# A change to a kernel

A Trainium2 kernel in Tile. Each change is traced through the code before it is run; then its result is given, and at the end why.

## The inputs

From the reference program:

~~~python
D_MODEL = 1024
BATCH = 1
SEQ = 1024
DEPTH = 1
PLE_DIM = 256
D_FF = 2816
EPS = 1e-6
GLA_HEADS = 4
GLA_DK = 128
GLA_DV = 256
GLA_LOWRANK = 16
GLA_TAU = 16.0
GLA_CHUNK = 64
DSA_HEADS = 8
DSA_LATENT = 128
IDX_HEADS = 8
IDX_DIM = 64
TOPK_MAX = 256
Q_BLOCK = 128
REL_BUCKETS = 32
REL_MAX_DIST = 128
IN_SIZES = (
    GLA_HEADS * GLA_DK,
    GLA_HEADS * GLA_DK,
    GLA_HEADS * GLA_DV,
    GLA_HEADS * GLA_DV,
    GLA_LOWRANK,
    DSA_HEADS * DSA_LATENT,
    DSA_LATENT,
    IDX_HEADS * IDX_DIM,
    IDX_DIM,
    IDX_HEADS,
    2 * D_MODEL,
)
D_IN = sum(IN_SIZES)
kernel_name = "gla_dsa_parallel_hybrid_macaron"
_drawn_inputs = setup_inputs
def setup_inputs(seed: int = 0) -> dict:
    key = jax.random.key(seed)
    ks = jax.random.split(key, 24)
    L, D, F = DEPTH, D_MODEL, D_FF
    def dense(k, shape, fan_in):
        return jax.random.normal(k, shape, jnp.float32) * (fan_in ** -0.5)
    def gain(k, shape):
        return 1.0 + 0.05 * jax.random.normal(k, shape, jnp.float32)
    return {
        "x": jax.random.normal(ks[0], (BATCH, SEQ, D), jnp.float32),
        "p": jax.random.normal(ks[1], (DEPTH, BATCH, SEQ, PLE_DIM), jnp.float32),
        "ffn1_norm": gain(ks[2], (L, D)),
        "ffn1_w_in": dense(ks[3], (L, D, 2 * F), D),
        "ffn1_w_out": dense(ks[4], (L, F, D), F),
        "mix_norm": gain(ks[5], (L, D)),
        "mix_w_in": dense(ks[6], (L, D, D_IN), D),
        "gla_alpha_w": dense(ks[7], (L, GLA_LOWRANK, GLA_HEADS * GLA_DK), GLA_LOWRANK),
        "gla_alpha_b": 0.1 * jax.random.normal(ks[8], (L, GLA_HEADS * GLA_DK), jnp.float32),
        "gla_out_norm": gain(ks[9], (L, GLA_HEADS * GLA_DV)),
        "gla_w_out": dense(ks[10], (L, GLA_HEADS * GLA_DV, D), GLA_HEADS * GLA_DV),
        "ckv_norm": gain(ks[11], (L, DSA_LATENT)),
        "dsa_w_out": dense(ks[12], (L, DSA_HEADS * DSA_LATENT, D), DSA_HEADS * DSA_LATENT),
        "rel_bias": 0.5 * jax.random.normal(ks[13], (REL_BUCKETS, DSA_HEADS), jnp.float32),
        "mix_w_out": dense(ks[14], (L, D, D), D),
        "ffn2_norm": gain(ks[15], (L, D)),
        "ffn2_w_in": dense(ks[16], (L, D, 2 * F), D),
        "ffn2_w_out": dense(ks[17], (L, F, D), F),
        "ple_norm": gain(ks[18], (L, D)),
        "ple_w_gate": dense(ks[19], (L, D, D), D),
        "ple_w_proj": dense(ks[20], (L, PLE_DIM, D), PLE_DIM),
        "final_norm": gain(ks[21], (D,)),
    }
def setup_inputs(seed=0):
    import zlib
    import numpy as np
    out = dict(_drawn_inputs(seed))
    spreads = {}
    factors = {'gla_alpha_b': 4.714,
     'gla_out_norm': 11.206,
     'ckv_norm': 8.0,
     'ffn2_norm': 3.299,
     'ple_norm': 55.328}
    for name, (base, spread) in spreads.items():
        noise = np.random.default_rng([zlib.crc32(name.encode()), seed]).standard_normal(out[name].shape)
        drawn = base * np.exp(spread * noise) if base else spread * noise
        out[name] = __import__('jax').numpy.asarray(drawn.astype(out[name].dtype))
    for name, factor in factors.items():
        out[name] = (out[name] * factor).astype(out[name].dtype)
    return out
~~~

## The kernel

This version passes the check below. Parts that the changes do not touch are left out, as marked.

~~~python
import collections
import math
from contextlib import ExitStack
import numpy as np
import concourse.bass as bass
import concourse.tile as tile
from concourse import mybir
F32 = mybir.dt.float32
FR = mybir.dt.float32r
U8 = mybir.dt.uint8
I32 = mybir.dt.int32
AF = mybir.ActivationFunctionType
ALU = mybir.AluOpType
AX = mybir.AxisListType
NOSYNC = mybir.DependencyInfo(mybir.DependencyClass.NoSync, mybir.DependencyReason.DATA)
PSUM = bass.MemoryType.PSUM
DRAM = bass.MemoryType.DRAM
P = 128
T = 1024
KD = 8
NF = 22
KP = KD // 2
FP = NF // 2
WINDOWS = ((0, 4), (4, 8), (8, 11))
ORDER = (0, 1, 2, 3, 4, 5, 6, 7)
AHEAD = 4
EPS = 1e-6
TOPK_PACE = 7.0
LAT_SHARE = 0.99
H = 4
LEVELS = (1, 2, 4, 8, 16, 32, 64)
AH = 8
SCALE = 128.0 ** -0.5
LOW31 = 2 ** 31 - 1
TINY = 2.0 ** -126
SIGNED = 6
TOPK_ROUND = 5.0
FUTURE = -2.0e38
NEG = -1.0e30
SEVEN = (1, 5, 6, 3, 7, 2, 4)
BLOCKS = ((1, 1), (1, 2), (2, 1), (2, 2))
BANK = {1: 0, 6: 0, 7: 0, 4: 0, 5: 1, 3: 1, 2: 2}
G1, GM, G2, GP, GF, GO = (8 * i for i in range(6))
GAB, GCK, NG = 48, 52, 53
MISC, IQ, DKV, GQ, GK, GV, DQ, GR, GT = 0, 1, 5, 6, 10, 14, 22, 30, 38
def F(ap):
    return ap.bitcast(F32)
class Layer:
    def __init__(self, tc, a):
        self.tc, self.nc, self.a = tc, tc.nc, a
        self.pe = None
        self.te, self.ve, self.ac, self.pl = (_InOrder(tc, getattr(tc.nc, e)) for e in ("tensor", "vector", "scalar", "gpsimd"))
    def pool(self, name, bufs=1, side=None, space=None):
        kw = {}
        if space is not None:
            kw["space"] = space
        if space is not DRAM:
            kw["reuse_waits"] = "tile"
        if side is not None:
            kw["side"] = side
        cm = self.tc.tile_pool(name=name, bufs=bufs, **kw)
        return cm
    def unit(self, pool, tag, name, dtype=F32, bufs=None, shape=(P, T)):
        kw = {} if bufs is None else {"bufs": bufs}
        return pool.tile(list(shape), dtype, tag=tag, name=name, **kw)
    def banks(self, **tags):
        if self.pe is not None:
            self.pe.close()
        self.pe = ExitStack()
        self.pp = self.pe.enter_context(self.pool("ps" + "".join(tags), space=PSUM))
        self.tags = tags
        self.turn = {"d": 0, "s": 0}
    def psum(self, shape, dtype, tag=None, name=None):
        if tag in self.tags:
            return self.pp.tile(shape, dtype, tag=tag, name=name, bufs=self.tags[tag])
        more = {"d": "e", "s": "t"}[tag]
        own = {"d": 2, "s": 1}[tag]
        n = own + self.tags.get(more, 0)
        i = self.turn[tag]
        self.turn[tag] = (i + 1) % n
        if i < own:
            return self.pg.tile(shape, dtype, tag=tag, name=name, bufs=own)
        return self.pp.tile(shape, dtype, tag=more, name=name, bufs=self.tags[more])
    def raw(self, src, kt, small=None):
        if small is not None:
            raw = small.tile([P, kt * P], F32, tag="m", name="wr")
        else:
            raw = self.wp.tile([P, kt * P], F32, tag="wr", name="wr", bufs=4)
        self.nc.sync.dma_start(raw, src)
        return raw
    def weight(self, src, kt, small=None, ac=None, eng=None, raw=None):
        nc = self.nc
        if raw is None:
            raw = self.raw(src, kt, small)
        if small is not None:
            wh, wl = (small.tile([P, kt * P], FR, tag="m", name=n) for n in ("wh", "wl"))
        else:
            wh, wl = (self.wp.tile([P, kt * P], FR, tag="w", name=n, bufs=5) for n in ("wh", "wl"))
        (ac or nc.scalar).activation(wh, raw, AF.Copy)
        (eng or self.weng).tensor_tensor(wl, raw, F(wh), op=ALU.subtract)
        return wh, wl
    def dense(self, src, kt, xs, w=None, halves=(0, 1), te=None, mid=None, order=None):
        te = te or self.nc.tensor
        wh, wl = w or self.weight(src, kt)
        ps = {h: self.psum([P, 512], F32, tag="d", name="pd") for h in halves}
        for i, k in enumerate(order or range(kt)):
            self.column(te, ps, (wh, wl), k, xs[k], i == 0, i == kt - 1)
            if mid is not None and i == kt - 3:
                next(mid, None)
        return [(slice(h * 512, h * 512 + 512), ps[h]) for h in halves]
    def column(self, te, ps, w, k, x, first, last):
        (wh, wl), (xh, xl) = w, x
        ks = slice(k * P, (k + 1) * P)
        for ww, moving in ((wh, (xh, xl)), (wl, (xh,))):
            for h in ps:
                for v in moving:
                    te.matmul(ps[h], ww[:, ks], v[:, h * 512:h * 512 + 512],
                              start=first and ww is wh and v is xh, stop=last and ww is wl)
    def split(self, src, pool, tag, gain=None, ac=None, eng=None):
        ac, eng = ac or self.nc.scalar, eng or self.nc.vector
        xh = pool.tile([P, T], FR, tag=tag, name="xh")
        xl = pool.tile([P, T], FR, tag=tag, name="xl")
        if gain is None:
            ac.activation(xh, src, AF.Copy)
            eng.tensor_tensor(xl, src, F(xh), op=ALU.subtract)
        else:
            g = self.gains[:, gain:gain + 1]
            ac.activation(xh, src, AF.Copy, scale=g)
            eng.scalar_tensor_tensor(xl, src, g, F(xh), op0=ALU.mult, op1=ALU.subtract)
        return xh, xl
    def rfactor(self, ss, n, out, direct=True, c0=0, c1=8):
        for _ in self.rsteps(ss, n, out, self.nc.tensor, direct, c0, c1):
            pass
    def rsteps(self, ss, n, out, te, direct=True, c0=0, c1=8):
        nc = self.nc
        nb = c1 - c0
        r = self.rp.tile([P, 8], F32, tag="r8", name="r8", bufs=2)[:, :nb]
# ... lines 138 to 155 left out
        rt = self.rp.tile([P, P], F32, tag="rt", name="rt", bufs=1)
        nc.vector.tensor_copy(rt[:nb, :], pt[:nb, :P])
        row = self.dr.tile([nb, P], F32, name="d_r")
        nc.sync.dma_start(row, rt[:nb, :])
        w = row[:, :]
        nc.sync.dma_start(out[:, c0 * P:c1 * P], bass.AP(w.tensor, w.offset, [[0, P], [1, nb * P]]))
    def products(self, a, w, plain):
        jobs = [_Job(a[w + "i"][f], KP, f < plain) for f in range(NF)]
        for wi, (k0, k1) in enumerate(WINDOWS):
            jobs += [_Job(a[f"{w}o{wi}"][n], k1 - k0) for n in range(KP)]
        return jobs
    def start(self, jobs):
        self.jobs = jobs
        self.loaded, self.ready, self.todo = 0, [], collections.defaultdict(list)
        self.next = (0, 0)
        self.load7()
    def load7(self):
        if self.loaded < len(self.jobs):
            j = self.jobs[self.loaded]
            self.loaded += 1
            for r, row in enumerate(((2, 1), (1, 1))):
                t = self.wp.tile([P, 1024], F32, tag="wr", name="wr", bufs=4)
                self.nc.sync.dma_start(t[:, :2 * j.n], j.src[r])
                for c in range(2):
                    j.blk[row[0], c + 1] = t[:, c * j.n:(c + 1) * j.n]
            j.w = {1: j.blk[1, 1], 2: j.blk[1, 2], 4: j.blk[2, 2], 7: j.blk[2, 1]}
    def sums7(self, job, step, eng=None):
        if job >= len(self.jobs):
            return
        j = self.jobs[job]
        p, x, y, op = (
            (5, (2, 1), (2, 2), ALU.add), (6, 5, (1, 1), ALU.subtract),
            (3, (1, 2), 6, ALU.subtract), (7, (1, 1), (2, 1), ALU.subtract))[step]
        x, y = (j.blk[v] if isinstance(v, tuple) else j.w[v] for v in (x, y))
        if p != 7:
            j.w[p] = self.wsp.tile([P, 512], F32, tag="ws", name="ws")[:, :j.n]
        (eng or self.pl).tensor_tensor(j.w[p], x, y, op=op)
    def headrest(self, src, n):
        w = self.wp.tile([P, 2, 512], FR, tag="w", name="w", bufs=5)
        self.ac.activation(w[:, 0, :n], src, AF.Copy)
        self.ve.tensor_tensor(w[:, 1, :n], src, F(w[:, 0, :n]), op=ALU.subtract)
        return w
    def split7(self):
        job, q = self.next
        if job < len(self.jobs):
            j = self.jobs[job]
            self.ready.append(self.headrest(j.blk[BLOCKS[q]] if j.plain else j.w[SEVEN[q]], j.n))
            self.next = (job, q + 1) if q < (3 if j.plain else 6) else (job + 1, 0)
    def seven(self, job):
        j, ps = self.jobs[job], {}
        for q, p in enumerate(SEVEN):
            at = BANK[p]
            new = at not in ps
            if new:
                ps[at] = self.psum([P, 512], F32, tag="d", name="pd")
            w = self.ready.pop(0)
            for i in range(j.n // P):
                x = j.ops[p][i]
                for ww, half in ((0, 0), (0, 1), (1, 0)):
                    self.te.matmul(ps[at], w[:, ww, i * P:(i + 1) * P], x[:, half * 512:half * 512 + 512],
                                   start=new and i == 0 and ww == 0 and half == 0,
                                   stop=(i + 1) * P == j.n and ww == 1, skip_group_check=True)
            j.done(p, ps[at])
            self.split7()
            if q < 4:
                self.sums7(job + 1, q, self.ve if job in self.crowded else None)
            if q == 3:
                self.load7()
            for f in self.todo.pop((job, q), []):
                f()
            yield q
    def later(self, job, q, f):
        self.todo[job + q // 7, q % 7].append(f)
    def head(self, src, pool, tag, gain=None):
        o = pool.tile([P, T], FR, tag=tag, name="xo")
        if gain is None:
            self.ac.activation(o[:, :512], src, AF.Copy)
        else:
            self.ac.activation(o[:, :512], src, AF.Copy, scale=gain)
        return o
    def rest(self, o, src, gain=None):
        if gain is None:
            self.ve.tensor_tensor(o[:, 512:], src, F(o[:, :512]), op=ALU.subtract)
        else:
            self.ve.scalar_tensor_tensor(o[:, 512:], src, gain, F(o[:, :512]), op0=ALU.mult, op1=ALU.subtract)
    def part(self, src, pool, tag):
        o = self.head(src, pool, tag)
        self.rest(o, src)
        return o
    def ffn(self, x, square, R, rs, gain2, d, keep, pool, hp, xa, follow, beside=None):
        nc = self.nc
        plain = sum(j.plain for j in self.jobs)
        lo, hi = slice(0, 512), slice(512, 1024)
        self.crowded = (NF - 1, NF)
        place = x.place
        def m(name="m"):
            return pool.tile([P, 512], F32, tag="m", name=name)
        if plain:
            for _ in range(4):
                self.split7()
            for j in range(KD):
                x.tile(j)
            for j in range(KD):
                square(j, x.hs[j])
            self.split7()
            self.split7()
            self.load7()
            x.sums(5)
# ... lines 264 to 268 left out
        H = [None] * KD
        hid, ts, sp = d["hid"], d["ts"], d["sp"]
        def source(p, j):
            t, h = {1: (hid[2 * j], lo), 2: (hid[2 * j + 1], lo), 3: (hid[2 * j + 1], hi), 5: (ts[2 * j], lo),
                    4: (ts[2 * j], hi), 6: (ts[2 * j + 1], lo), 7: (ts[2 * j + 1], hi)}[p]
            return t[:, h]
        def feed(wi):
# ... lines 276 to 278 left out
            def ask():
                while todo and len(asked) < 6:
                    p, i = todo.pop(0)
                    t = None
                    if wi or p not in (5, 6):
                        t = m("b")
                        nc.sync.dma_start(t, source(p, k0 + i))
                    asked.append((t, p, i))
            ask()
            yield 0
            for c in range(n):
                ask()
                t, p, i = asked.pop(0)
                if t is None:
                    pl, tag = place(p)
                    ops[wi][p][i] = o = pl.tile([P, T], FR, tag=tag, name="xo")
# ... lines 295 to 298 left out
        def bring(n):
            for j in (2 * n, 2 * n + 1):
                H[j] = hp.tile([P, T], F32, tag="h", name="hr")
                nc.sync.dma_start(H[j], (keep or self.a["xT"])[j])
        us = {}
        def sums(f):
            b1, b2 = us.pop(f - 1), us.pop(f)
            def apart(p, src):
                if f < 2 * WINDOWS[0][1]:
                    xh, xl = (pool.tile([P, 512], FR, tag="m", name="m") for _ in range(2))
                    self.ac.activation(xh, src, AF.Copy)
                    self.ve.tensor_tensor(xl, src, F(xh), op=ALU.subtract)
                    for h, t in ((lo, xh), (hi, xl)):
                        nc.sync.dma_start(sp[f - 1 + p - 5][:, h], F(t))
            ta, tb = (hp.tile([P, T], F32, tag="h", name="ts") for _ in range(2))
            self.later(f + 1, 2, lambda: (
                self.ve.tensor_tensor(ta[:, lo], b1[:, hi], b1[:, lo], op=ALU.subtract),
                self.pl.tensor_tensor(tb[:, hi], b2[:, hi], b1[:, hi], op=ALU.subtract)))
            self.later(f + 1, 4, lambda: self.ve.tensor_tensor(tb[:, lo], b2[:, hi], ta[:, lo], op=ALU.subtract))
            self.later(f + 1, 5, lambda: (
                self.pl.tensor_tensor(ta[:, hi], b2[:, lo], tb[:, lo], op=ALU.subtract),
                nc.sync.dma_start(ts[f - 1], ta), nc.sync.dma_start(ts[f], tb)))
            self.later(f + 1, 3, lambda: apart(5, ta[:, lo]))
            self.later(f + 1, 5, lambda: apart(6, tb[:, lo]))
        def hidden(f):
            g = pool.tile([P, T], F32, tag="t", name="g")
            u = us[f] = hp.tile([P, T], F32, tag="h", name="u")
            tt = self.ve.tensor_tensor
            def times_r(t, h):
                (self.ve if f in self.crowded else self.pl).tensor_tensor(t, t, R[:, h], op=ALU.mult)
            def final(A):
                self.ve.scalar_tensor_tensor(u[:, lo], A, 0.5, g[:, lo], op0=ALU.mult, op1=ALU.mult)
                nc.sync.dma_start(hid[f], u)
                if f % 2:
                    sums(f)
            def done(p, ps):
                if p in (1, 5, 6):
                    t, h = {1: (g, lo), 5: (u, hi), 6: (g, hi)}[p]
                    self.ac.activation(t[:, h], ps, AF.Copy)
                elif p == 7:
                    tt(u[:, hi], u[:, hi], ps, op=ALU.add)
                    self.ac.activation(g[:, hi], g[:, hi], AF.Silu)
                    times_r(g[:, hi], hi)
                elif p == 4:
                    self.ve.scalar_tensor_tensor(u[:, hi], u[:, hi], 0.5, g[:, hi], op0=ALU.mult, op1=ALU.mult)
                    self.ac.activation(g[:, lo], g[:, lo], AF.Silu)
                    times_r(g[:, lo], lo)
                    self.later(f + 1, 1, lambda: final(ps))
                else:
                    h = lo if p == 2 else hi
                    tt(g[:, h], g[:, h], ps, op=ALU.add)
                    tt(g[:, h], g[:, h], R[:, h], op=ALU.mult)
            return done
        def added(n, begin):
            def done(p, ps):
                i, h = {1: (0, lo), 5: (1, hi), 6: (0, hi), 3: (0, hi), 7: (1, hi), 2: (0, lo), 4: (1, lo)}[p]
                if begin and p == 1:
                    for x in (2 * n, 2 * n + 1):
                        H[x] = hp.tile([P, T], F32, tag="h", name="hr")
                t = H[2 * n + i][:, h]
                if begin and p in (1, 5, 6, 4):
                    self.ac.activation(t, ps, AF.Copy)
                else:
                    self.ve.tensor_tensor(t, t, ps, op=ALU.add)
            return done
        def late(x, h):
            t = m()
            nc.sync.dma_start(t, (keep or self.a["xT"])[x][:, h])
            self.later(NF + 2, 2 * x + (h is hi), lambda: self.ve.tensor_tensor(H[x][:, h], H[x][:, h], t, op=ALU.add))
        for f in range(plain, NF):
            self.jobs[f].ops = x.xs
        for wi in range(len(WINDOWS)):
            for n in range(KP):
                j = self.jobs[NF + wi * KP + n]
                j.ops, j.done = ops[wi], added(n, wi == 0 and n == 0)
        pps, ws = [], []
        def matmuls(f, kp, i, a, h, first, last):
            w, o, ps = ws[f][2 * a + i], x.alone[2 * kp + i, h], pps[f][a, h]
            ks = slice(kp * P, (kp + 1) * P)
            for ww, v in ((0, 0), (0, 512), (1, 0)):
                self.te.matmul(ps, w[:, ww, ks], o[:, v:v + 512], start=first and ww == 0 and v == 0,
                               stop=last and ww == 1)
        def evacuate(f):
            g = pool.tile([P, T], F32, tag="t", name="g")
            u = us[f] = (pool.tile([P, T], F32, tag="t", name="u") if f + 1 < plain else
                         hp.tile([P, T], F32, tag="h", name="u"))
            for a, t in enumerate((g, u)):
                for h in (lo, hi):
                    self.ve.tensor_tensor(t[:, h], pps[f][a, h.start], R[:, h], op=ALU.mult)
            self.ac.activation(g, g, AF.Silu)
            self.ve.scalar_tensor_tensor(u, u, 0.5, g, op0=ALU.mult, op1=ALU.mult)
            nc.sync.dma_start(hid[f], u)
            if f % 2:
                sums(f)
        if plain:
            pps.append({(a, h): self.psum([P, 512], F32, tag="d", name="pd") for a in range(2) for h in (0, 512)})
            ws.append([self.ready.pop(0) for _ in BLOCKS])
            for kp in range(KP):
                for a, i in ((a, i) for a in range(2) for i in range(2)) if kp == KP - 1 else \
                        ((a, i) for i in range(2) for a in range(2)):
                    for h in (0, 512):
                        matmuls(0, kp, i, a, h, kp == 0 and i == 0, kp == KP - 1 and i == 1)
            pps.append({})
            ws.append([self.ready.pop(0) for _ in BLOCKS])
            for a, h in ((0, 0), (0, 512), (1, 0), (1, 512)):
                if (a, h) == (1, 0):
                    next(rs, None)
                elif (a, h) == (0, 512):
                    next(rs)
                    x.sums(6)
                elif (a, h) == (1, 512):
                    evacuate(0)
                pps[1][a, h] = self.psum([P, 512], F32, tag="d", name="pd")
                for kp in range(KP):
                    for i in range(2):
                        matmuls(1, kp, i, a, h, kp == 0 and i == 0, kp == KP - 1 and i == 1)
            self.sums7(plain, 0, self.ve)
            self.split7()
            self.sums7(plain, 1, self.ve)
            self.sums7(plain, 2, self.ve)
            self.split7()
            self.split7()
            x.sums(7)
            self.sums7(plain, 3, self.ve)
            self.split7()
            self.later(plain, 1, lambda: evacuate(1))
        else:
            for q in (1, 2):
                self.later(plain, q, lambda: next(rs, None))
        self.later(plain, 0, lambda: x.sums(4))
        for q in (1, 2):
            self.later(plain, q, lambda q=q: x.rests(4, (2 * q - 2, 2 * q - 1)))
        feeds, made, turn = None, 0, 0
        follow, raws, xn = list(follow), [], None
        for job in range(plain, len(self.jobs)):
            if job < NF:
                self.jobs[job].done = hidden(job)
            out = job - NF
            last = job == len(self.jobs) - 1
            if out + 1 in (0, KP, 2 * KP):
                wi = (out + 1) // KP
                made, turn = 0, 0
                total, freed = 7 * (WINDOWS[wi][1] - WINDOWS[wi][0]), self.jobs[job].n // P
            if out == 2 * KP:
                square, Rn, rsn = self.squares(pool)
                xn = [None] * KD
            def take(*js):
                for j in js:
                    xn[j] = self.split(H[j], xa, "x", gain2 + j, self.ac, self.ve)
            for q in self.seven(job):
                if feeds is not None and out + 1 not in (-1, KP - 1, 2 * KP - 1):
                    turn += 1
                    while made < min(total, -(-total * turn // 13), freed * turn):
                        made = next(feeds)
                    if made == total:
                        feeds = None
                if out + 2 in (0, KP, 2 * KP) and q == 5:
                    feeds = feed((out + 2) // KP)
                    next(feeds)
                if 0 <= out < KP - 1 and q == 2:
                    bring(out + 1)
                if out == 1 and q in (3, 5):
                    for h in (lo, hi):
                        late(q // 4, h)
                if out > 2 * KP and q in (2, 4):
                    j = 2 * (out - 2 * KP - 1) + (q == 4)
                    square(j, H[j])
                    if j < 2:
                        take(j)
                if last:
                    if q < len(follow):
                        raws.append(self.raw(follow[q], KD))
# ... lines 471 to 478 left out
    def squares(self, tpool):
        ss = self.unit(self.rp, "ss", "ss", bufs=1)
        R = self.unit(self.rp, "R", "R", bufs=1)
        def square(j, h, tpool=tpool):
            if j == 0:
                self.ac.activation(ss, h, AF.Square)
            else:
                sq = self.unit(tpool, "t", "sq")
                self.ac.activation(sq, h, AF.Square)
                self.ve.tensor_tensor(ss, ss, sq, op=ALU.add)
        return square, R, self.rsteps(ss, T, R, self.te)
    def run(self):
# ... lines 491 to 498 left out
        for nm, n in (("h", 8), ("q", 4), ("k", 4), ("v", 8), ("sgr", 8), ("dq", 8), ("gate", 16),
                      ("og", 16), ("od", 16), ("hid", NF), ("h2", KD)):
            d[nm] = [dr.tile([P, T], F32, name=f"d_{nm}{i}") for i in range(n)]
        d["sp"] = [dr.tile([P, T], F32, name=f"d_sp{i}") for i in range(2 * KP)]
        d["ts"] = [dr.tile([P, T], F32, name=f"d_ts{i}") for i in range(NF)]
        d["dkv"] = dr.tile([P, T], F32, name="d_dkv")
        d["bias"] = dr.tile([P, AH, 256], F32, name="d_bias")
        d["rel"] = dr.tile([AH, 384], F32, name="d_rel")
# ... lines 507 to 510 left out
        xp = ex.enter_context(self.pool("x", bufs=16, side="right"))
        ef = ExitStack()
        hp = _Tagged(ef.enter_context(self.pool("h1")), {"h": 8})
        fp = self.wsp = _Tagged(ef.enter_context(self.pool("f1")), {"xb": 12, "t": 3, "m": 7, "ws": 3})
        self.gains = cp.tile([P, NG], F32, name="gains")
        nc.sync.dma_start(self.gains, a["gains"])
        self.first = []
# ... lines 518 to 524 left out
        self.ident = cp.tile([P, P], F32, name="ident")
        nc.sync.dma_start(self.ident, a["consts"][:, 0:128])
        self.ones = cp.tile([P, P], F32, name="ones")
        nc.vector.memset(self.ones, 1.0)
        self.mhalf = cp.tile([P, 16], F32, name="mhalf")
        nc.vector.memset(self.mhalf, -0.5)
        x = _Operands(self, hs, G1, True, lambda p: (xp, "x") if p < 5 else (fp, "xb"))
        hs, xs, R, rs = self.ffn(x, *self.squares(fp), GM, d, None, fp, hp, xp, (a["wm"][MISC], a["wm"][IQ]))
        for j in range(KD):
            nc.sync.dma_start(d["h"][j], hs[j])
# ... lines 535 to 539 left out
        mv = em.enter_context(self.pool("mv"))
        self.mixer_in(xs, (R, rs), d, mk, mv)
        self.banks(qk=3, pv=1, t=1)
        ea = ExitStack()
        at = ea.enter_context(self.pool("at"))
        gates = self.project([(GT + i, d["gate"][i], AF.Sigmoid) for i in range(16)], xs, R, mv)
        self.weave(self.latent(d, mk, at), gates, LAT_SHARE)
        ea.close()
# ... lines 548 to 552 left out
        ex = ExitStack()
        xp = ex.enter_context(self.pool("x2", bufs=16, side="right"))
        ey = ExitStack()
        yp = ey.enter_context(self.pool("y", bufs=16))
        hp = _Tagged(ey.enter_context(self.pool("h2")), {"h": 8})
        em = ExitStack()
        mg = _Tagged(em.enter_context(self.pool("mg")), {"t": 3})
        hs = [None] * KD
        fp = None
        x = _Operands(self, hs, G2, False, lambda p: (yp, "x") if p in (1, 2, 3, 5) else (fp, "xb"))
        square, R, rs = self.squares(mg)
        last = self.mixer_out(d, mg, xp, yp, hp, x, square)
        em.close()
        ex.close()
        ef = ExitStack()
        fp = self.wsp = _Tagged(ef.enter_context(self.pool("f2")), {"xb": 12, "t": 3, "m": 7, "ws": 3})
        self.start(self.products(a, "w2", 0))
        self.load7()
        self.sums7(0, 0, self.ve)
        self.split7()
        self.sums7(0, 1, self.ve)
        self.split7()
        x.sums(6, range(3))
        self.sums7(0, 2, self.ve)
        self.split7()
        x.sums(7, range(3))
        last()
        square(KD - 1, hs[KD - 1], fp)
        x.sums(6, (3,))
        x.tile(KD - 1)
        self.sums7(0, 3, self.ve)
        self.split7()
        x.sums(7, (3,))
        pxs = []
        def embedding():
            for j in range(2):
                pj = self.unit(fp, "t", "pj")
                nc.sync.dma_start(pj, a["pT"][j])
                pxs.append(self.split(pj, fp, "xb"))
        hs, xs, R, rs = self.ffn(x, square, R, rs, GP, d, d["h2"], fp, hp, yp, (a["wpg"][0], a["wpg"][1]), embedding)
        ss = self.unit(fp, "xb", "ss")
        Rf = self.unit(fp, "xb", "Rf")
        for half in range(2):
            cs = slice(half * 512, half * 512 + 512)
            def gate(n):
                return self.dense(a["wpg"][n], KD, xs, halves=(half,))[0][1]
            def proj(n, te=None):
                return self.dense(None, 2, pxs, w=self.weight(a["wpp"][n], 2, fp), halves=(half,), te=te)[0][1]
            done = []
            if half == 0:
                ws = [self.first.pop(0) for _ in range(2)]
                pgs = [{0: self.psum([P, 512], F32, tag="d", name="pd")} for _ in ws]
                for i, k in enumerate(ORDER[:6]):
                    self.column(self.te, pgs[0], ws[0], k, xs[k], i == 0, False)
                pps = [proj(0, self.te)]
                for i, k in enumerate(ORDER[:6]):
                    self.column(self.te, pgs[1], ws[1], k, xs[k], i == 0, False)
                pps.append(proj(1, self.te))
                for n in range(2):
                    for k in ORDER[6:]:
                        self.column(self.te, pgs[n], ws[n], k, xs[k], False, k == ORDER[-1])
                next(rs)
                pps.append(proj(2, self.te))
                pgs.append({0: self.dense(a["wpg"][2], KD, xs, halves=(0,), te=self.te, mid=rs)[0][1]})
                done = [(pp, pg[0]) for pp, pg in zip(pps, pgs)]
            for n in range(KD):
                pg, pp = done.pop(0)[::-1] if done else (gate(n), proj(n))
                t = self.unit(fp, "t", "t1")
                g, y = t[:, :512], t[:, 512:]
# ... lines 622 to 641 left out
        es.close()
    def weave(self, first, second, share):
        c1 = c2 = 0.0
        while True:
# ... lines 646 to 655 left out
        for _ in second:
            pass
    def mixer_in(self, xs, R, d, mk, mv):
        nc, a = self.nc, self.a
        wm = a["wm"]
        R, rs = R
        cm = mk.tile([P, P], F32, name="cm")
        nc.sync.dma_start(cm, a["consts"][:, 256:384])
        self.m1 = mk.tile([P, 256], F32, name="m1")
# ... lines 665 to 669 left out
        def proj(i, **kw):
            return self.dense(wm[i], KD, xs, **kw)
        first = [proj(MISC, te=self.te, w=self.first.pop(0), order=ORDER)]
        next(rs)
        first.append(proj(IQ, te=self.te, w=self.first.pop(0), mid=rs))
        self.weng = nc.vector
        self.misc = misc = mi.tile([P, T], F32, name="misc")
        for hs, pm in first[0]:
            nc.vector.tensor_tensor(misc[:, hs], pm, R[:, hs], op=ALU.mult)
        zero = mv.tile([P, T], F32, tag="ev", name="zero", bufs=2)
        nc.vector.memset(zero, 0.0)
        kst = mx.tile([P, T], FR, name="kst")
        kz0 = mx.tile([P, T], FR, name="kz0")
        kz1 = mx.tile([P, T], FR, name="kz1")
        klo = mx.tile([P, T], FR, tag="rl", name="klo", bufs=2)
# ... lines 685 to 692 left out
        iw = mx.tile([P, 8, 8], F32, name="iw")
        sc = [None, None] + [mk.tile([P, (b + 1) * P], F32, name=f"sc{b}") for b in range(2, 8)]
        self.sc = sc
        def index_query(n):
            q = mv.tile([P, T], F32, tag="ev", name="iq", bufs=2)
            for hs, pq in proj(IQ + n) if n else first[1]:
                nc.vector.tensor_tensor(q[:, hs], pq, R[:, hs], op=ALU.mult)
            qh = [mx.tile([P, T], FR, tag="qh", name="qh", bufs=4) for _ in range(2)]
            ql = mx.tile([P, T], FR, tag="ql", name="ql", bufs=2)
# ... lines 702 to 708 left out
        def index_score(n, qh, ql):
            for b in range(2, 8):
                nk = (b + 1) * P
                bs = slice(b * P, (b + 1) * P)
                for i in range(2):
# ... lines 714 to 722 left out
                    r = mx.tile([P, T], F32, tag="rl", name="relu", bufs=2)
# ... lines 724 to 741 left out
        dkv = mv.tile([P, T], F32, tag="ev", name="dkv", bufs=2)
# ... lines 743 to 757 left out
        for t, _ in enumerate(self.project(todo, xs, R, mv)):
# ... lines 759 to 766 left out
        for _ in rounds:
            pass
        eg.close()
    def topk(self, sc, cm, mv):
# ... lines 771 to 773 left out
        def small(name, dtype=F32):
            return mv.tile([P, 6], dtype, name=f"k_{name}")
# ... lines 776 to 778 left out
        junk = [mv.tile([P, T], U8, name=f"k_junk{i}") for i in range(2)]
# ... lines 780 to 786 left out
        ve = _InOrder(self.tc, nc.vector)
# ... lines 788 to 800 left out
        def update(bit, signed):
            c = slice(SIGNED - 2, 6) if signed else slice(0, SIGNED - 2)
            ve.tensor_tensor(t[:, c], s[:, c], thr[:, c], op=ALU.is_ge)
            ve.tensor_scalar(inc[:, c], t[:, c], -2.0 ** 31 if bit == 31 else 2.0 ** bit, None, op0=ALU.mult)
            ve.tensor_tensor(key[:, c], key[:, c], inc[:, c], op=ALU.bitwise_or)
            if bit == 31:
                ve.tensor_scalar(flip[:, c], key[:, c], 31, None, op0=ALU.arith_shift_right)
                ve.tensor_scalar(flip[:, c], flip[:, c], LOW31, None, op0=ALU.bitwise_xor)
                ve.tensor_scalar(flip[:, c], flip[:, c], LOW31 if signed else -2 ** 31, None,
                                 op0=ALU.bitwise_and if signed else ALU.bitwise_or)
# ... lines 811 to 846 left out
        for b in bl:
            n, c = (b + 1) * P, slice(b - 2, b - 1)
            le = junk[:, :n]
            eq, cum = (mv.tile([P, T], F32, tag="ev", name=nm, bufs=2)[:, :n] for nm in ("eq", "cum"))
# ... lines 851 to 858 left out
    def project(self, todo, xs, R, mv):
        nc = self.nc
        for w, dst, kind in todo:
            z = mv.tile([P, T], F32, tag="ev", name="z", bufs=2)
# ... lines 863 to 871 left out
    def gla(self, d, gp):
        nc, a = self.nc, self.a
        c8 = "p (c t) -> p c t"
        lm = gp.tile([P, len(LEVELS), 64], U8, name="lm")
        lf = gp.tile([P, len(LEVELS) * 64], F32, tag="A", name="lf", bufs=1)
        nc.sync.dma_start(lf, a["consts"][:, 1024:])
        nc.vector.tensor_copy(lm, lf.rearrange("p (l t) -> p l t", t=64))
        aw = gp.tile([P, H * P], F32, name="aw")
        nc.sync.dma_start(aw, a["alpha_w"])
        BUFS = {"e": 3, "X": 2, "o": 2}
        def u(tag, shape=(P, T), dtype=F32):
            return gp.tile(list(shape), dtype, tag=tag, name=f"g_{tag}", bufs=BUFS.get(tag, 1))
        def quarters(n=P):
            for g in range(2):
                yield slice(g * 4, g * 4 + 4), self.psum([P, 4, n], F32, tag="s", name="pq"), range(4 * g, 4 * g + 4)
        for h in range(H):
# ... lines 888 to 905 left out
            V = u("V", shape=(P, 8, 256))
# ... lines 907 to 914 left out
            A = u("A", shape=(P, 8, P))
# ... lines 916 to 921 left out
            for li, m in enumerate(LEVELS):
                nn = T // (2 * m)
                v3 = lambda t: t.rearrange("p (n j) -> p n j", j=2 * m)
                E, X = u("e"), u("X")
# ... lines 926 to 944 left out
            dec = gp.tile([P, 8], F32, tag="dec", name="dec", bufs=2)
# ... lines 946 to 960 left out
            S = u("S", shape=(P, 8, 256))
# ... lines 962 to 1005 left out
    def latent(self, d, mk, at):
        nc, a = self.nc, self.a
        BUFS = {"l": 5, "pt": 4, "q": 4, "ct": 2}
        def u(tag, shape=(P, T), dtype=F32):
            return at.tile(list(shape), dtype, tag=tag, name=f"a_{tag}", bufs=BUFS.get(tag, 1))
# ... lines 1011 to 1014 left out
        J = u("l")[:, :P]
# ... lines 1016 to 1021 left out
        X = u("pt", shape=(P, 4, 256))
# ... lines 1023 to 1042 left out
        ckh = at.tile([P, 8, P], FR, name="ckh")
        ckl = at.tile([P, 8, P], FR, name="ckl")
# ... lines 1045 to 1053 left out
        for pair in range(AH // 2):
            qs = []
            bias = at.tile([P, 2, 256], F32, tag="bias", name="bias", bufs=2)
# ... lines 1057 to 1061 left out
            for b in range(8):
# ... lines 1063 to 1066 left out
                for i in range(2):
# ... lines 1068 to 1077 left out
                    nm = at.tile([P, 256], F32, tag="nm", name="nm", bufs=4)
# ... lines 1079 to 1082 left out
                    st = at.tile([P, 6], F32, tag="st", name="st", bufs=4)
# ... lines 1084 to 1106 left out
                for s0 in range(0, b + 1, 4):
                    s1 = min(s0 + 4, b + 1)
                    ph = u("pt", shape=(P, 4, 256), dtype=FR)
                    pl = u("pt", shape=(P, 4, 256), dtype=FR)
                    for s in range(s0, s1, 2):
                        e = min(s + 2, s1) - s
# ... lines 1113 to 1116 left out
                        src = pt[:, :e].rearrange("p a b c -> p a (b c)")
                        xs = slice(s - s0, s - s0 + e)
                        nc.scalar.activation(ph[:, xs, :], src, AF.Copy)
                        nc.vector.tensor_tensor(pl[:, xs, :], src, F(ph[:, xs, :]), op=ALU.subtract)
                    for s in range(s0, s1):
                        x = s - s0
# ... lines 1123 to 1125 left out
                oh = at.tile([P, 256], FR, tag="oh", name="oh", bufs=2)
                ol = at.tile([P, 256], FR, tag="ol", name="ol", bufs=2)
# ... lines 1128 to 1134 left out
    def reload(self, src, pool):
        nc = self.nc
        xs = []
        for j in range(KD):
            xh = pool.tile([P, T], FR, tag="x", name="xh")
            xl = pool.tile([P, T], FR, tag="x", name="xl")
            nc.sync.dma_start(F(xh), src[2 * j])
            nc.sync.dma_start(F(xl), src[2 * j + 1])
            xs.append((xh, xl))
        return xs
    def mixer_out(self, d, mg, xp, yp, hp, x, square):
        nc, a = self.nc, self.a
        xs, ys, hs = [], [], x.hs
        ogs = self.reload(d["og"], xp)
        for n in range(KD):
            g = mg.tile([P, T], F32, tag="t", name="g")
            nc.sync.dma_start(g, d["gate"][n])
            y = hp.tile([P, T], F32, tag="h", name=f"y{n}")
            for h_, py in self.dense(a["wgo"][n], KD, ogs):
                nc.vector.tensor_tensor(y[:, h_], py, g[:, h_], op=ALU.mult)
            ys.append(y)
        ods = self.reload(d["od"], yp)
        for n in range(KD):
            g = mg.tile([P, T], F32, tag="t", name="g")
            nc.sync.dma_start(g, d["gate"][8 + n])
            y = ys[n]
            for h_, py in self.dense(a["wdo"][n], KD, ods):
                nc.vector.tensor_tensor(g[:, h_], py, g[:, h_], op=ALU.mult)
            nc.gpsimd.tensor_tensor(y, y, g, op=ALU.add)
            xs.append(self.split(y, xp, "x"))
        for n in range(KD):
            h = hs[n] = hp.tile([P, T], F32, tag="h", name=f"hm{n}")
            nc.sync.dma_start(h, d["h"][n])
            pss = self.dense(a["wmo"][n], KD, xs)
            def add(n=n, h=h, pss=pss):
                for h_, py in pss:
                    self.ve.tensor_tensor(h[:, h_], py, h[:, h_], op=ALU.add)
                nc.sync.dma_start(d["h2"][n], h)
            if n == KD - 1:
                return add
            add()
            square(n, h)
            x.tile(n)
            if n % 2 == 0:
                x.sums(5, (n // 2,))
                x.scaled((n // 2,))
class _InOrder:
    def __init__(self, tc, eng):
        self.tc, self.eng, self.last = tc, eng, None
    def __getattr__(self, name):
        def call(*args, **kw):
            ins = getattr(self.eng, name)(*args, **kw)
            if self.last is not None:
                self.tc.add_manual_dep(ins.ins, self.last, NOSYNC, reason="program order")
            self.last = ins.ins.name
            return ins
        return call
class _Job:
    def __init__(self, src, kps, plain=False):
        self.src, self.n, self.blk, self.plain = src, kps * P, {}, plain
class _Operands:
    def __init__(self, layer, hs, gain, plain, place):
        self.k, self.hs, self.plain, self.place = layer, hs, plain, place
        self.xs = {p: [None] * KP for p in SEVEN}
        self.alone, self.at = {}, {}
        self.gains = [layer.gains[:, gain + j:gain + j + 1] for j in range(KD)]
    def tile(self, j):
        lo, hi = slice(0, 512), slice(512, 1024)
        k, h, g = self.k, self.hs[j], self.gains[j]
        two = ([(1, lo)] + [(0, hi)] * self.plain) if j % 2 == 0 else [(3, hi), (2, lo)]
        os = [k.head(h[:, c], *self.place(p), g) for p, c in two]
        for (p, c), o in zip(two, os):
            k.rest(o, h[:, c], g)
            self.alone[j, c.start] = o
            if p:
                self.xs[p][j // 2] = o
    def scaled(self, kps=range(KP)):
        for c in (slice(0, 512), slice(512, 1024)):
            for kp in kps:
                t = self.hs[2 * kp][:, c]
                self.k.ac.activation(t, t, AF.Copy, scale=self.gains[2 * kp])
    def sums(self, p, kps=range(KP)):
        lo, hi = slice(0, 512), slice(512, 1024)
        for kp in kps:
            y1, y2 = self.hs[2 * kp], self.hs[2 * kp + 1]
            if p == 5:
                self.at[p, kp] = o = y1[:, lo]
                self.k.ve.tensor_tensor(o, y1[:, hi], o, op=ALU.subtract)
            else:
                self.at[p, kp] = o = {6: y1[:, lo], 7: y1[:, hi], 4: y2[:, lo]}[p]
                self.k.ve.scalar_tensor_tensor(o, y2[:, lo] if p == 4 else y2[:, hi], self.gains[2 * kp + 1],
                                               y1[:, hi] if p == 7 else y1[:, lo], op0=ALU.mult, op1=ALU.subtract)
        for kp in kps:
            self.xs[p][kp] = self.k.head(self.at[p, kp], *self.place(p), self.gains[2 * kp] if p == 5 else None)
        if p != 4:
            self.rests(p, kps)
    def rests(self, p, kps=range(KP)):
        for kp in kps:
            self.k.rest(self.xs[p][kp], self.at[p, kp], self.gains[2 * kp] if p == 5 else None)
class _Tagged:
    def __init__(self, pool, bufs):
        self.p, self.b = pool, bufs
    def tile(self, shape, dtype, tag=None, name=None, bufs=None):
        return self.p.tile(shape, dtype, tag=tag, name=name, bufs=bufs or self.b.get(tag, 1))
def _bucket(dist):
    d = np.maximum(dist, 0)
    ratio = np.maximum(d, 1).astype(np.float32) / np.float32(16)
    large = 16 + (np.log(ratio) / np.float32(math.log(8.0)) * np.float32(16)).astype(np.int32)
    return np.where(d < 16, d, np.minimum(large, 31))
def _consts():
# ... lines 1245 to 1251 left out
    for j in range(256):
        b = int(_bucket(np.array(255 - j)))
        c[b, 640 + j] += r
        c[31, 640 + j] -= r
    for l, m in enumerate(LEVELS):
        node, up = i // (2 * m), (i % (2 * m)) >= m
        c[:, 1024 + l * 64:1024 + (l + 1) * 64] = ((node[:, None] == node[None, :]) & (~up[:, None]))[:, up]
    return c
def _tiles(w, n):
    kt = w.shape[0] // P
    return np.ascontiguousarray(w.reshape(kt, P, n, P).transpose(2, 1, 0, 3).reshape(n, P, kt * P))
def _blocks(w, kp, n, pairs):
    w = w.reshape(kp, 2, P, 2, n, P) if pairs == "far" else w.reshape(kp, 2, P, n, 2, P).transpose(0, 1, 2, 4, 3, 5)
    w = w.transpose(4, 3, 2, 1, 0, 5)[:, ::-1]
    return np.ascontiguousarray(w).reshape(n, 2, P, 2 * kp * P)
def _cols(v):
    return v.reshape(-1, P).T
# ... lines 1269 to 1297 left out
def kernel(**inputs):
# ... lines 1299 to 1302 left out
    aps = {n: nc.dram_tensor(n, v.shape, mybir.dt.from_np(v.dtype), kind="ExternalInput").ap()
           for n, v in arrays.items()}
    aps["out"] = nc.dram_tensor("out", (KD, P, T), F32, kind="ExternalOutput").ap()
# ... lines 1306 to 1311 left out
~~~

## The check

Each version is built for the chip and then run in the instruction-level simulator with its race detector on. The run must end, and the outputs must be finite and agree with the reference within bounds. A version can fail by a data race, a semaphore race, a deadlock, NaN or inf, wrong values, a read of memory that it has not written, or a refusal by the build. The simulator fills memory that was never written with NaN and refuses most reads of bytes that still belong to an earlier tile. Tile gives a tile its slot at its first write; tiles of one tag take their slots in the order in which the code first writes them, while other ready work may be reordered; a deadlock over slots is found when the kernel is built. The race detector takes semaphore waits and drains, with what follows from them, as order. Queue order serves between TensorE's matmuls and transposes, except in the row-tile case below; on another engine it does not order a compute instruction's write after an earlier compute instruction's read, whatever the distance. It also counts as data races, when nothing orders them, two engines on one PSUM bank and 32-partition quadrant, reads included; two matmuls from different row tiles of one tiling mode into one bank and quadrant; and two Pool instructions in which different Q7 cores both read or both write the same 16 partitions, the cores being counted from each operand's start partition. A wait on an engine's compute instruction covers its earlier compute instructions. Most reads of SBUF or PSUM bytes last written under another tensor's name are refused, padding included.

## Change 1, to the kernel above

~~~diff
--- before.py
+++ after.py
@@ -217,9 +217,10 @@
                                    stop=(i + 1) * P == j.n and ww == 1, skip_group_check=True)
             j.done(p, ps[at])
             self.split7()
-            if q < 4:
-                self.sums7(job + 1, q, self.ve if job in self.crowded else None)
-            if q == 3:
+            step = q - 3 if job == 0 else q
+            if 0 <= step < 4:
+                self.sums7(job + 1, step, self.ve if job in self.crowded else None)
+            if step == 3:
                 self.load7()
             for f in self.todo.pop((job, q), []):
                 f()
@@ -348,7 +349,16 @@
                     h = lo if p == 2 else hi
                     tt(g[:, h], g[:, h], ps, op=ALU.add)
                     tt(g[:, h], g[:, h], R[:, h], op=ALU.mult)
-            return done
+            def first(p, ps):
+                if p == 3:
+                    held.append(ps)
+                    return
+                if p == 7:
+                    next(rs, None)
+                    done(3, held.pop())
+                done(p, ps)
+            held = []
+            return done if f or plain else first
         def added(n, begin):
             def done(p, ps):
                 i, h = {1: (0, lo), 5: (1, hi), 6: (0, hi), 3: (0, hi), 7: (1, hi), 2: (0, lo), 4: (1, lo)}[p]
@@ -422,12 +432,15 @@
             self.sums7(plain, 3, self.ve)
             self.split7()
             self.later(plain, 1, lambda: evacuate(1))
+            self.later(plain, 0, lambda: x.sums(4))
+            for q in (1, 2):
+                self.later(plain, q, lambda q=q: x.rests(4, (2 * q - 2, 2 * q - 1)))
         else:
-            for q in (1, 2):
-                self.later(plain, q, lambda: next(rs, None))
-        self.later(plain, 0, lambda: x.sums(4))
-        for q in (1, 2):
-            self.later(plain, q, lambda q=q: x.rests(4, (2 * q - 2, 2 * q - 1)))
+            end = KD - 1
+            self.later(0, 0, lambda: (x.tile(end, (0,)), x.bare(7, (KP - 1,))))
+            self.later(0, 1, lambda: (x.heads(7), x.rests(7), x.tile(end, (1,))))
+            self.later(0, 2, lambda: (next(rs), x.bare(4, (KP - 1,)), x.heads(4)))
+            self.later(0, 3, lambda: x.rests(4))
         feeds, made, turn = None, 0, 0
         follow, raws, xn = list(follow), [], None
         for job in range(plain, len(self.jobs)):
@@ -561,28 +574,25 @@
         fp = None
         x = _Operands(self, hs, G2, False, lambda p: (yp, "x") if p in (1, 2, 3, 5) else (fp, "xb"))
         square, R, rs = self.squares(mg)
-        last = self.mixer_out(d, mg, xp, yp, hp, x, square)
+        self.wsp = _Halves(mg)
+        def begin():
+            self.start(self.products(a, "w2", 0))
+            for i in (0, 1, 3, 2):
+                self.sums7(0, i, self.ve)
+        last = self.mixer_out(d, mg, xp, yp, hp, x, square, begin)
+        for _ in range(3):
+            self.split7()
         em.close()
         ex.close()
         ef = ExitStack()
         fp = self.wsp = _Tagged(ef.enter_context(self.pool("f2")), {"xb": 12, "t": 3, "m": 7, "ws": 3})
-        self.start(self.products(a, "w2", 0))
         self.load7()
-        self.sums7(0, 0, self.ve)
-        self.split7()
-        self.sums7(0, 1, self.ve)
-        self.split7()
-        x.sums(6, range(3))
-        self.sums7(0, 2, self.ve)
-        self.split7()
-        x.sums(7, range(3))
+        x.heads(6, range(KP - 1))
         last()
+        x.bare(6, (KP - 1,))
+        x.heads(6, (KP - 1,))
+        x.rests(6)
         square(KD - 1, hs[KD - 1], fp)
-        x.sums(6, (3,))
-        x.tile(KD - 1)
-        self.sums7(0, 3, self.ve)
-        self.split7()
-        x.sums(7, (3,))
         pxs = []
         def embedding():
             for j in range(2):
@@ -1142,7 +1152,7 @@
             nc.sync.dma_start(F(xl), src[2 * j + 1])
             xs.append((xh, xl))
         return xs
-    def mixer_out(self, d, mg, xp, yp, hp, x, square):
+    def mixer_out(self, d, mg, xp, yp, hp, x, square, begin):
         nc, a = self.nc, self.a
         xs, ys, hs = [], [], x.hs
         ogs = self.reload(d["og"], xp)
@@ -1162,10 +1172,18 @@
                 nc.vector.tensor_tensor(g[:, h_], py, g[:, h_], op=ALU.mult)
             nc.gpsimd.tensor_tensor(y, y, g, op=ALU.add)
             xs.append(self.split(y, xp, "x"))
+        w = raws = None
         for n in range(KD):
+            if n == KD - 2:
+                raws = [self.raw(a["wmo"][i], KD) for i in (n, n + 1)]
+                begin()
+                w = self.weight(None, KD, raw=raws[0])
             h = hs[n] = hp.tile([P, T], F32, tag="h", name=f"hm{n}")
             nc.sync.dma_start(h, d["h"][n])
-            pss = self.dense(a["wmo"][n], KD, xs)
+            pss = self.dense(a["wmo"][n], KD, xs, w=w)
+            if n == KD - 2:
+                w = self.weight(None, KD, raw=raws[1])
+                self.split7()
             def add(n=n, h=h, pss=pss):
                 for h_, py in pss:
                     self.ve.tensor_tensor(h[:, h_], py, h[:, h_], op=ALU.add)
@@ -1173,11 +1191,14 @@
             if n == KD - 1:
                 return add
             add()
+            x.tile(n)
             square(n, h)
-            x.tile(n)
             if n % 2 == 0:
                 x.sums(5, (n // 2,))
                 x.scaled((n // 2,))
+            else:
+                for p in (6, 7, 4):
+                    x.bare(p, (n // 2,))
 class _InOrder:
     def __init__(self, tc, eng):
         self.tc, self.eng, self.last = tc, eng, None
@@ -1192,16 +1213,27 @@
 class _Job:
     def __init__(self, src, kps, plain=False):
         self.src, self.n, self.blk, self.plain = src, kps * P, {}, plain
+class _Halves:
+    def __init__(self, pool):
+        self.pool, self.half = pool, None
+    def tile(self, shape, dtype, tag, name):
+        if self.half is None:
+            t = self.pool.tile([P, T], dtype, tag="t", name=name)
+            t, self.half = t[:, :512], t[:, 512:]
+        else:
+            t, self.half = self.half, None
+        return t
 class _Operands:
     def __init__(self, layer, hs, gain, plain, place):
         self.k, self.hs, self.plain, self.place = layer, hs, plain, place
         self.xs = {p: [None] * KP for p in SEVEN}
         self.alone, self.at = {}, {}
         self.gains = [layer.gains[:, gain + j:gain + j + 1] for j in range(KD)]
-    def tile(self, j):
+    def tile(self, j, which=(0, 1, 2)):
         lo, hi = slice(0, 512), slice(512, 1024)
         k, h, g = self.k, self.hs[j], self.gains[j]
         two = ([(1, lo)] + [(0, hi)] * self.plain) if j % 2 == 0 else [(3, hi), (2, lo)]
+        two = [t for i, t in enumerate(two) if i in which]
         os = [k.head(h[:, c], *self.place(p), g) for p, c in two]
         for (p, c), o in zip(two, os):
             k.rest(o, h[:, c], g)
@@ -1214,6 +1246,11 @@
                 t = self.hs[2 * kp][:, c]
                 self.k.ac.activation(t, t, AF.Copy, scale=self.gains[2 * kp])
     def sums(self, p, kps=range(KP)):
+        self.bare(p, kps)
+        self.heads(p, kps)
+        if p != 4:
+            self.rests(p, kps)
+    def bare(self, p, kps=range(KP)):
         lo, hi = slice(0, 512), slice(512, 1024)
         for kp in kps:
             y1, y2 = self.hs[2 * kp], self.hs[2 * kp + 1]
@@ -1224,10 +1261,9 @@
                 self.at[p, kp] = o = {6: y1[:, lo], 7: y1[:, hi], 4: y2[:, lo]}[p]
                 self.k.ve.scalar_tensor_tensor(o, y2[:, lo] if p == 4 else y2[:, hi], self.gains[2 * kp + 1],
                                                y1[:, hi] if p == 7 else y1[:, lo], op0=ALU.mult, op1=ALU.subtract)
+    def heads(self, p, kps=range(KP)):
         for kp in kps:
             self.xs[p][kp] = self.k.head(self.at[p, kp], *self.place(p), self.gains[2 * kp] if p == 5 else None)
-        if p != 4:
-            self.rests(p, kps)
     def rests(self, p, kps=range(KP)):
         for kp in kps:
             self.k.rest(self.xs[p][kp], self.at[p, kp], self.gains[2 * kp] if p == 5 else None)
~~~

### Trace

1. The diff, hunk by hunk.
- `seven`: for job 0, `sums7(job + 1, ·)` moves to q = 3..6 and `load7` to q = 6. Tags "ws" and "wr".
- `hidden`: `first` replaces `done` for f = 0 when `plain` = 0. It holds the PSUM tile of p = 3 until p = 7 and calls `next(rs, None)` there.
- `ffn`: the non-plain branch defers `x.tile(7)` and the p = 7 and p = 4 operands to (0,0)..(0,3). Tags "x", "xb", "h".
- `run`: `begin` forms job 0's weight sums in `_Halves(mg)`, tag "t". Three `split7` calls precede `em.close()`. The p = 6 work is regrouped.
- `mixer_out`: raw loads for n = 6, 7, `begin` and one `split7` are added. `tile` precedes `square`. `bare` of 6, 7, 4 runs at odd n.
- `_Halves` is new. `tile` gains `which`. `sums` is cut into `bare`, `heads`, `rests`.

2. The first FFN. It has `plain` = 2 (`pps[0]`, `pps[1]`), so `seven` starts at job 2, `step = q`, and `hidden` returns `done`. The two moved `later` calls keep their keys and their order after `evacuate(1)`. Its instruction stream is unchanged.

3. Job 0's weight sums, order (0, 1, 3, 2). w5 = b21 + b22, w6 = w5 − b11, w7 = b11 − b21 in place on b21, w3 = b12 − w6. Is b21 overwritten too early? Step 0 is its only other reader and comes first. Step 2 does not read it. The values match the old order.

4. Lifetime of the `_Halves` tiles. Tile A holds w5 and w6. Tile B holds w3 in its low half, and its high half is never read. The splits follow `SEVEN`: w1 at n = 6 in `mixer_out`, then w5, w6, w3 in `for _ in range(3)`. All three reads precede `em.close()`, and `self.wsp` is rebound to `fp` before any later `sums7`. Tag "t" of `mg` has 3 slots: A, B and the `sq` of `square(6)`. That is three, and `square(7)` uses `fp`. It fits.

5. Tag "wr", `bufs=4`. `raws` takes 2 slots and job 0's `load7` takes 2. Job 1's `load7` needs the slots of `raws`, which the two `weight` calls read and free. Job 2 loads at (0,6), and job 0's blocks are last read by the w4 split at (0,2). Job 3 loads at (1,3), after job 1's w4 split at (1,2). Each slot is free in time.

6. Tag "w", `bufs=5`. wh and wl for n = 6 and n = 7 plus w1 make 5. w5 and w6 take the slots of dense 6. w3 takes a slot of dense 7, whose matmuls need `xs` and PSUM tiles freed by earlier `add` calls, not by `last()`. So the w3 split ahead of `last()` on `self.ve` makes no cycle. `ready` holds 4 entries at entry, as before.

7. Split timing in job 0. The splits are w7 at q = 0, w2 at q = 1, w4 at q = 2 and job 1's w1 at q = 3. Job 1's w5 splits at q = 4 (sum at q = 3), w6 at q = 5 (sum at q = 4), w3 at q = 6 (sum at q = 5), and w7 at (1,0) (sum at q = 6). Each sum is one step ahead of its split. The three "ws" slots suffice, because job 2's w5 is formed at (1,0), after job 1's w5 was split.

8. Operand values for kp = 0..2. At odd n, `tile` and `square` read h before `bare(4)` overwrites `y2[:, lo]`. `bare(6)` precedes `bare(4)`, which reads its result in `y1[:, lo]`. Nothing rewrites `y1[:, lo]` before `heads(6)`. For kp = 3: `bare(6)` follows `last()`, x3 and `bare(7)` come at (0,0), x7 and x2 at (0,1), `bare(4)` and `heads(4)` at (0,2), `rests(4)` at (0,3). The uses are p = 3 at q = 3, p = 7 at q = 4, p = 2 at q = 5, p = 4 at q = 6. Every operand is written before its matmul. "x" holds 4 × 4 = 16 and "xb" holds 3 × 4 = 12, equal to the pool sizes.

9. `first` and R. The old code made two `next(rs)` calls. The new code makes one at (0,2) and one at p = 7, just before `done(3)`, the first reader of `R[:, hi]`. The held tile is `BANK` 1, used only by p = 5 and p = 3, so the p = 7 matmuls into `BANK` 0 leave it alone. `done(3)` still precedes the Silu in `done(7)`. The body of `rsteps` is left out.

10. Tag "h" in the second FFN: `hp = _Tagged(... "h2", {"h": 8})`. `mixer_out` leaves hs[0..7] in all 8 slots. `hidden(0)` declares `u = us[f] = hp.tile([P, T], F32, tag="h", name="u")`, the ninth tile. Its first write is in `done(5)` at q = 1: `self.ac.activation(t[:, h], ps, AF.Copy)` with t = u. Is any hs tile finished by then?
- In `seven`, `j.done(p, ps[at])` runs before `self.todo.pop((job, q), [])`. At q = 1 the write of u is therefore traced before the work of (0,1).
- hs[0], hs[2], hs[4], hs[6]: `at[7, kp]` is `y1[:, hi]`, read by `x.heads(7)` at (0,1).
- hs[1], hs[3], hs[5], hs[7]: `at[4, kp]` is `y2[:, lo]`, read by `x.heads(4)` at (0,2).
- All eight tiles still have a reader traced after the write of u.

11. Can those readers run ahead of the write? `heads` calls `self.k.head`, which issues `self.ac.activation(o[:, :512], src, ...)`. `self.ac` is an `_InOrder`, and `add_manual_dep(ins.ins, self.last, NOSYNC, ...)` chains each call behind the one before. The chain at q = 1 is: the write of u, the head of the w2 split, `heads(7)` for kp = 0..3, the x2 head, and at q = 2 `heads(4)`. The write of u waits for a slot. A slot frees only after `heads(7)` or `heads(4)`, and both wait for the write of u. This is a cycle.

12. The old code for comparison. `x.sums(7, ...)` finished before `ffn`, and `x.sums(4)` at (0,0) made the last reads of `y1[:, lo]`. The even hs tiles were thus finished before q = 1, and u took one of those slots. Moving `heads(7)` to (0,1) removes that release. Lines 264 to 268 of `ffn` are left out. They come before the job loop and cannot remove the printed reads at (0,1) and (0,2).

13. The remaining places. The new `bare` calls are VectorE operations on SBUF halves that start at partition 0. The `sums7` calls in `begin` run on `self.ve` with F32 operands. No pool size changes, since `_Halves` uses the existing 4 KiB "t" slots. `last()` still writes `d["h2"][7]` after its adds, and `bare(4, (3,))` overwrites hs[7] later under Tile's dependency tracking.

14. Weighing. Steps 2 to 9 and 13 close. Steps 10 and 11 give a slot cycle on tag "h" of pool "h2" between the first write of `u` and `heads(7)` and `heads(4)` on the ordered ScalarE chain. It holds on every schedule. The forecast is a deadlock over slots, found when the kernel is built and before any simulation.

Verdict before the run: it deadlocks (chance of passing: 5 in 100).

### Result

The version deadlocked.

~~~text
DeadlockException: Deadlock detected!
Tile wr_15550 (needed by I-15551, InstDMACopy from kernel.py::178) is waiting for a slot of tag 'wr' (without tag= or offset=, a tile's tag is its name) of pool 'w1' (bufs=4); all of that tag's slots are held by wr_15192, wr_15194, wr_15346, wr_15348.
Tile u_15370 (needed by I-15405, InstActivation from kernel.py::1207) is waiting for a slot of tag 'h' of pool 'h2' (bufs=8); all of that tag's slots are held by hm0_14752, hm1_14823, hm2_14896, hm3_14969, hm4_15042, hm5_15115, hm6_15206, hm7_15280.
If the tiles on a line above must be live at the same time, raise bufs= for their tag or give some of them another tag.
  line 1342, in kernel: with tile.TileContext(nc, schedule_with_timeline_sim=True) as tc:
~~~

## Why change 1 failed

Another version passed the same check. Against the failing version:

~~~diff
--- before.py
+++ after.py
@@ -323,7 +323,7 @@
             self.later(f + 1, 5, lambda: apart(6, tb[:, lo]))
         def hidden(f):
             g = pool.tile([P, T], F32, tag="t", name="g")
-            u = us[f] = hp.tile([P, T], F32, tag="h", name="u")
+            u = us[f] = (hp if f or plain else pool).tile([P, T], F32, tag="h" if f or plain else "t", name="u")
             tt = self.ve.tensor_tensor
             def times_r(t, h):
                 (self.ve if f in self.crowded else self.pl).tensor_tensor(t, t, R[:, h], op=ALU.mult)
~~~

The message's second tile line is the fault: `u_15370` waits for tag 'h' of pool 'h2' (bufs=8), held by `hm0_14752` to `hm7_15280`. In `hidden(0)`, `u = us[f] = hp.tile([P, T], F32, tag="h", name="u")` is the ninth tile, first written by `self.ac.activation(t[:, h], ps, AF.Copy)` in `done(5)` at q = 1. `seven` calls `j.done` before `self.todo.pop`, so this write precedes the work of (0,1). The change put `x.heads(7)`, which reads hm0, hm2, hm4, hm6, at (0,1), and `x.heads(4)`, which reads hm1, hm3, hm5, hm7, at (0,2). Both issue on `self.ac`, and `_InOrder` chains them behind the write of `u`.

The rule comes from the code and the message: a slot frees after its tile's last reader, and every tile has a reader behind the waiting write. The kernel before the change has the same `u` line. There `x.sums(7, ...)` ran before `ffn` and `x.sums(4)` at (0,0), which freed the even tiles before q = 1.

The 'wr' line is likely a consequence, since splits reading those blocks sit later on the same chain.

The repair takes `u` from `pool` with tag "t" when f and `plain` are 0. Its 3 slots hold `g`, `u` and the `sq` of `square(KD - 1, ...)`. Job 1's `u` is first written at (1,1), after those readers. This cures the cycle.

On a chip. The build stops while the instructions are being ordered, so no program exists and nothing reaches a chip.

The trace in hindsight. Steps 10 and 11 decided it: the ninth "h" tile is first written at q = 1, ahead of `heads(7)` and `heads(4)` on the `self.ac` chain. 

The message's 'wr' line does not overturn step 5, since the passing version alters no "wr" line. Step 9 rested on the left-out `rsteps` for two `next(rs)` calls sufficing. Step 2 inferred `plain` = 2 from `pps[0]` and `pps[1]`, the call being left out. Step 12 set aside left-out lines of `ffn`. The passing version keeps all of that code, which settles those doubts for the check, along with steps 3 to 8. The trace named no second fault.

To carry over. When a change defers the last reads of tiles that fill every slot of a tag, find the first write of the next tile of that tag. Check that at least one slot's tile has no reader chained behind that write on an engine held in program order by manual dependencies.
